# A change to a kernel

A Trainium2 kernel in Tile. Each change is traced through the code before it is run; then its result is given, and at the end why.

## The inputs

From the reference program:

~~~python
D_MODEL = 1024
BATCH = 1
SEQ = 256
DEPTH = 2
D_MIX = D_MODEL
D_POOL = D_MIX // 2
D_HGRN = D_MIX - D_POOL
POOL_WINDOWS = (2, 4, 8, 16)
N_POOL_GROUPS = len(POOL_WINDOWS)
POOL_GROUP_DIM = D_POOL // N_POOL_GROUPS
HGRN_HEADS = 4
HGRN_HEAD_DIM = D_HGRN // HGRN_HEADS
CHUNK = 64
D_IN = D_POOL + 4 * D_HGRN
D_FF = ((8 * D_MODEL // 3 + 127) // 128) * 128
ALPHA = (2.0 * DEPTH) ** 0.25
BETA = (8.0 * DEPTH) ** -0.25
LN_EPS = 1e-5
RMS_EPS = 1e-6
kernel_name = "macaron_pool_hgrn2_deepnorm_hybrid"
_drawn_inputs = setup_inputs
def setup_inputs(seed: int = 0) -> dict:
    key = jax.random.key(seed)
    ks = jax.random.split(key, 16)
    nrm = jax.random.normal
    f32 = jnp.float32
    x = nrm(ks[0], (BATCH, SEQ, D_MODEL), f32)
    w_in = nrm(ks[1], (DEPTH, D_MODEL, D_IN), f32) * D_MODEL ** -0.5
    pool_w = nrm(ks[2], (DEPTH, N_POOL_GROUPS, POOL_GROUP_DIM, POOL_GROUP_DIM), f32) * POOL_GROUP_DIM ** -0.5
    pool_scale = 1.0 + 0.02 * nrm(ks[3], (DEPTH, D_POOL), f32)
    lb_param = 0.5 * nrm(ks[4], (DEPTH, D_HGRN), f32)
    hgrn_norm_g = 1.0 + 0.02 * nrm(ks[5], (DEPTH, HGRN_HEAD_DIM), f32)
    w_out = nrm(ks[6], (DEPTH, D_MIX, D_MODEL), f32) * (D_MIX ** -0.5 * BETA)
    ffn1_gate = nrm(ks[7], (DEPTH, D_MODEL, D_FF), f32) * D_MODEL ** -0.5
    ffn1_up = nrm(ks[8], (DEPTH, D_MODEL, D_FF), f32) * D_MODEL ** -0.5
    ffn1_down = nrm(ks[9], (DEPTH, D_FF, D_MODEL), f32) * (D_FF ** -0.5 * BETA)
    ffn2_gate = nrm(ks[10], (DEPTH, D_MODEL, D_FF), f32) * D_MODEL ** -0.5
    ffn2_up = nrm(ks[11], (DEPTH, D_MODEL, D_FF), f32) * D_MODEL ** -0.5
    ffn2_down = nrm(ks[12], (DEPTH, D_FF, D_MODEL), f32) * (D_FF ** -0.5 * BETA)
    ln_g = 1.0 + 0.02 * nrm(ks[13], (DEPTH, 3, D_MODEL), f32)
    ln_b = 0.02 * nrm(ks[14], (DEPTH, 3, D_MODEL), f32)
    return {"x": x, "w_in": w_in, "pool_w": pool_w, "pool_scale": pool_scale, "lb_param": lb_param,
            "hgrn_norm_g": hgrn_norm_g, "w_out": w_out, "ffn1_gate": ffn1_gate, "ffn1_up": ffn1_up,
            "ffn1_down": ffn1_down, "ffn2_gate": ffn2_gate, "ffn2_up": ffn2_up, "ffn2_down": ffn2_down,
            "ln_g": ln_g, "ln_b": ln_b}
def setup_inputs(seed=0):
    import zlib
    import numpy as np
    out = dict(_drawn_inputs(seed))
    spreads = {}
    factors = {'pool_scale': 8.0, 'hgrn_norm_g': 8.0}
    for name, (base, spread) in spreads.items():
        noise = np.random.default_rng([zlib.crc32(name.encode()), seed]).standard_normal(out[name].shape)
        drawn = base * np.exp(spread * noise) if base else spread * noise
        out[name] = __import__('jax').numpy.asarray(drawn.astype(out[name].dtype))
    for name, factor in factors.items():
        out[name] = (out[name] * factor).astype(out[name].dtype)
    return out
~~~

## The kernel

This version passes the check below.

~~~python
from contextlib import ExitStack
import numpy as np
import concourse.bass as bass
import concourse.tile as tile
from concourse import mybir
from concourse.masks import make_identity
from concourse._compat import with_exitstack
F32 = mybir.dt.float32
F32R = mybir.dt.float32r
U8 = mybir.dt.uint8
AF = mybir.ActivationFunctionType
ALU = mybir.AluOpType
PSUM = bass.MemoryType.PSUM
P = 128
D = 1024
S = 256
DEPTH = 2
KT = D // P
DFF = 2816
GW = 256
NG = DFF // GW
NB = 5
NH = 4
ET = 1024
ALPHA = (2.0 * DEPTH) ** 0.25
LN_EPS = 1e-5
RMS_EPS = 1e-6
S32, FAR, S128, M128, M32, S8, M8, ODD = 0, 128, 224, 320, 512, 704, 832, 1024
WINDOWS = (2, 4, 8, 16)
PAD = 16
WOUT_ORDER = (4, 5, 6, 7, 0, 1, 2, 3)
TINY = 2.0 ** -60
NEG = -1e30
RAW, NW, NX, ND = 5, 8, 2, 6
AHEAD, BEHIND = 100, 400
PINNED, STARTED = 4, 4
HT = 6
WARM = 14
class Later:
    def __init__(self):
        self.clock, self.count, self.queue = 0, 0, []
    def __call__(self, slots, fn):
        self.queue.append((self.clock + slots, self.count, fn))
        self.count += 1
    def run(self, until):
        while self.queue:
            item = min(self.queue, key=lambda q: q[:2])
            if item[0] > until:
                return
            self.queue.remove(item)
            item[2]()
    def tick(self):
        self.clock += 1
        self.run(self.clock)
    def wait(self, ready):
        while not ready():
            item = min(self.queue, key=lambda q: q[:2])
            self.queue.remove(item)
            item[2]()
@with_exitstack
def trunk(ctx: ExitStack, tc: tile.TileContext, t, out: bass.AP):
    nc = tc.nc
    pool = lambda name, bufs, **kw: ctx.enter_context(tc.tile_pool(name=name, bufs=bufs, **kw))
    cp = pool("const", 1)
    rawp = pool("raw", RAW)
    wp = pool("w", NW)
    xp = pool("x", 3)
    xtp = pool("xt", 1)
    sp = pool("small", 2)
    gbp = pool("gb", 1)
    psa = pool("psa", 4, space=PSUM)
    psg = pool("psg", 4, space=PSUM)
    ctx.enter_context(tc.manual_schedule(engines={mybir.EngineType.PE}))
    later = Later()
    def scoped(name):
        p = tc.tile_pool(name=name, bufs=1, side="right", reuse_waits="tile")
        return p, p.__enter__()
    def mm3(ps, lh, ll, wh, wl, start, stop):
        nc.tensor.matmul(ps, lh, wh, start=start, stop=False)
        nc.tensor.matmul(ps, lh, wl, start=False, stop=False)
        nc.tensor.matmul(ps, ll, wh, start=False, stop=stop)
        later.tick()
    def halves(dst_h, dst_l, src):
        first = nc.scalar.copy(dst_h, src)
        return first, nc.vector.tensor_tensor(dst_l, src, dst_h.bitcast(F32), ALU.subtract)
    pinned = [0]
    class Weight:
        def __init__(self, src, ring, bufs, cuts=1):
            self.src, self.ring, self.bufs, self.cuts = src, ring, bufs, cuts
            self.uses = 2
            self.parts = None
            stream.append(self)
        def load(self):
            p = wp if self.ring == "w" else scope[0]
            older = rings.setdefault(self.ring, []) if p else None
            if p is None or len(older) >= self.bufs and older[-self.bufs].uses:
                return False
            older.append(self)
            self.raw = rawp.tile([P, ET], F32, name="raw")
            wh = p.tile([P, ET], F32R, name=self.ring + "h", bufs=self.bufs)
            wl = p.tile([P, ET], F32R, name=self.ring + "l", bufs=self.bufs)
            self.parts = (wh, wl)
            if self.cuts == 1:
                self.fetch(0)
                first, second = self.split(0)
                if position[0] < STARTED + 6:
                    tc.keep_in_program_order(first)
                if pinned[0]:
                    tc.keep_in_program_order(second)
                pinned[0] = max(0, pinned[0] - 1)
            return True
        def cut(self, c):
            return slice(c * ET // self.cuts, (c + 1) * ET // self.cuts)
        def fetch(self, c):
            nc.sync.dma_start(self.raw[:, self.cut(c)], self.src[:, self.cut(c)])
        def split(self, c):
            cs = self.cut(c)
            return halves(self.parts[0][:, cs], self.parts[1][:, cs], self.raw[:, cs])
        def used(self):
            self.uses -= 1
            if not self.uses:
                advance()
    stream, rings, scope, position = [], {}, [None], [0]
    def advance():
        with tc.high_priority(offset=-BEHIND):
            while position[0] < len(stream) and stream[position[0]].load():
                position[0] += 1
    def open_ffn():
        guard, scope[0] = scoped("ffn")
        advance()
        return guard
    def close_ffn(guard):
        scope[0] = None
        for ring in ("x", "d"):
            rings.pop(ring, None)
        guard.__exit__(None, None, None)
    x, xT = [None, None], [None, None]
    xt2 = xtp.tile([P, KT, 2, 2, P], F32R, name="xt")
    xth, xtl = (xt2[:, :, n].rearrange("p k h t -> p h k t") for n in range(2))
    place = [0, 1]
    class Transposed:
        def __init__(self, hf, nat, slots=(), cuts=(0, 4, 8)):
            self.h, self.l = xth[:, place[hf]], xtl[:, place[hf]]
            self.nat, self.cuts, self.done = nat, list(cuts), 0
            for n in slots:
                later(n, self.part)
        def part(self):
            a, b = self.cuts[0], self.cuts[1]
            pt = psg.tile([P, 4 * P], F32, name="gu").rearrange("p (k t) -> p k t", k=4)
            for k in range(a, b):
                nc.tensor.transpose(pt[:, k - a, :], self.nat[:, k * P:(k + 1) * P], ident)
            halves(self.h[:, a:b, :], self.l[:, a:b, :], pt[:, 0:b - a, :])
            self.done = b
            self.cuts.pop(0)
    def project(hf, ps, ws):
        xt = xT[hf]
        for kt in range(KT):
            later.wait(lambda: xt.done > kt)
            wh, wl = ws[kt // 2].parts
            cs = slice((kt % 2) * 512, (kt % 2) * 512 + 512)
            mm3(ps, xt.h[:, kt, :], xt.l[:, kt, :], wh[:, cs], wl[:, cs], kt == 0, kt == KT - 1)
            if kt % 2:
                ws[kt // 2].used()
    nc.scalar.preload_act_table_set("silu_and_others")
    def load_x(hf):
        x[hf] = xp.tile([P, D], F32, name="x")
        late_dma(x[hf], t["x"][hf * P:(hf + 1) * P, :])
    ident = cp.tile([P, P], F32, name="ident")
    make_identity(nc, ident)
    neghalf = cp.tile([P, NH], F32, name="neghalf")
    nc.gpsimd.memset(neghalf, -0.5)
    cumM = cp.tile([P, 2, 1024], F32R, name="cumM")
    masks = cp.tile([P, 896], U8, name="masks")
    fix = cp.tile([P, 4, PAD], F32, name="fix")
    pscale = cp.tile([P, DEPTH, 4], F32, name="pscale")
    gn = cp.tile([P, DEPTH], F32, name="gn")
    la = cp.tile([P, 512], F32, name="la")
    lm = cp.tile([P, 512], F32, name="lm")
    def late_dma(dst, src):
        tc.keep_in_program_order(nc.sync.dma_start(dst, src))
    def load_consts():
        for j in range(2):
            cm = rawp.tile([P, 1024], F32, name="raw")
            late_dma(cm, t["cumM"][:, j, :])
            nc.scalar.copy(cumM[:, j, :], cm)
        st = rawp.tile([P, 896], F32, name="raw")
        late_dma(st, t["masks"])
        nc.vector.tensor_copy(masks, st)
        late_dma(fix, t["fix"].to_broadcast([P, 4, PAD]))
        late_dma(pscale, t["pscale"])
        late_dma(gn, t["gn"])
    def load_gb(l, i):
        g = gbp.tile([P, D], F32, name="lng")
        b = gbp.tile([P, D], F32, name="lnb")
        late_dma(g, t["ln_g"][l, i:i + 1, :].to_broadcast([P, D]))
        late_dma(b, t["ln_b"][l, i:i + 1, :].to_broadcast([P, D]))
        return g, b
    def layer_norm(hf, accs, scale, gb, slots, last=False):
        z = xp.tile([P, D], F32, name="x")
        st = sp.tile([P, 2, 6], F32, name="st")
        mv = sp.tile([P, 2], F32, name="mv")
        rs = sp.tile([P, 1], F32, name="rs")
        for c in range(2):
            cs = slice(c * 512, c * 512 + 512)
            nc.vector.scalar_tensor_tensor(z[:, cs], accs[c], scale, x[hf][:, cs], ALU.mult, ALU.add)
            nc.vector.bn_stats(st[:, c, :], z[:, cs])
        nc.vector.bn_aggr(mv, st.rearrange("p a b -> p (a b)"))
        nc.vector.tensor_scalar_add(rs, mv[:, 1:2], LN_EPS / ALPHA ** 2)
        nc.gpsimd.tensor_tensor(rs, rs, neghalf[:, 0:1], ALU.pow)
        for c in range(2):
            cs = slice(c * 512, c * 512 + 512)
            nc.vector.scalar_tensor_tensor(z[:, cs], z[:, cs], mv[:, 0:1], gb[0][:, cs], ALU.subtract, ALU.mult)
            nc.vector.scalar_tensor_tensor(z[:, cs], z[:, cs], rs, gb[1][:, cs], ALU.mult, ALU.add)
            if last:
                nc.sync.dma_start(out[hf * P:(hf + 1) * P, cs], z[:, cs])
        x[hf] = z
        pinned[0] = PINNED
        if not last:
            xT[hf] = Transposed(hf, z, slots)
    class FFN:
        def __init__(self, l, w, ln_i, first=False, last=False):
            gu, dn = t["gu"][l, w], t["dn"][l, w]
            self.first, self.last, self.mixer_next = first, last, not w
            self.slots = ((16, 18), (16, 18) if w else (13, 14))
            self.accs = [None, None]
            self.gw, self.dw, self.ht = {}, {}, {}
            self.ln = (l, ln_i)
            self.gb = None
            for g in range(NG):
                self.gw[g] = []
                for kq in range(4):
                    extra = (4 * g + kq) % (NW + NX) >= NW
                    self.gw[g].append(Weight(gu[g, kq], *(("x", NX) if extra else ("w", NW)),
                                             2 if first and g == 0 else 1))
                for n in {0: [], 1: [0, 1], 2: [], NG - 1: [NG - 2, NG - 1]}.get(g, [g - 1]):
                    self.dw[n] = [Weight(dn[2 * n + i], "d", ND) for i in range(2)]
        def G(self, g, n):
            if self.turned(g):
                ps = [psg.tile([P, 2 * S], F32, name="gu") for _ in range(2)]
                for part in range(2):
                    for kt in range(KT):
                        later.wait(lambda: min(xT[0].done, xT[1].done) > kt)
                        self.columns(kt, n, part, ps[part], self.gw[g])
                        if kt % 2 and part:
                            self.gw[g][kt // 2].used()
                self.gate_turned(g, n, ps)
                return
            hf = n
            ps = psg.tile([P, 2 * GW], F32, name="gu")
            project(hf, ps, self.gw[g])
            self.gate(g, hf, ps)
        def turned(self, g):
            return 1 < g < NG - 1
        def columns(self, kt, i, part, ps, ws):
            wh, wl = ws[kt // 2].parts
            c = (kt % 2) * 512 + part * GW + i * P
            x = xt2[:, kt].rearrange("p l h t -> p (l h t)")
            nc.tensor.matmul(ps, wh[:, c:c + P], x, start=kt == 0, stop=False)
            nc.tensor.matmul(ps[:, S:2 * S], wl[:, c:c + P], x[:, 0:S], start=False, stop=kt == KT - 1)
            if kt % 2:
                later.tick()
        def gate_turned(self, g, i, ps):
            gate = scope[0].tile([P, S], F32, name="sil", bufs=2)
            h = scope[0].tile([P, S], F32, name="hn", bufs=2)
            hth = scope[0].tile([P, 2, P], F32R, name="hth", bufs=HT)
            htl = scope[0].tile([P, 2, P], F32R, name="htl", bufs=HT)
            with tc.high_priority(offset=AHEAD):
                for dst, p in zip((gate, h), ps):
                    nc.scalar.copy(dst, p[:, S:2 * S])
                    nc.vector.tensor_tensor(dst, p[:, 0:S], dst, ALU.add)
                nc.scalar.activation(gate, gate, AF.Silu)
                nc.vector.tensor_tensor(h, h, gate, ALU.mult)
                halves(hth.rearrange("p h t -> p (h t)"), htl.rearrange("p h t -> p (h t)"), h)
            self.ht[g, i] = (hth, htl)
        def gate(self, g, hf, ps):
            sil = scope[0].tile([P, GW], F32, name="sil", bufs=2)
            hn = scope[0].tile([P, GW], F32, name="hn", bufs=2)
            with tc.high_priority(offset=AHEAD):
                nc.scalar.activation(sil, ps[:, 0:GW], AF.Silu)
                nc.vector.tensor_tensor(hn, sil, ps[:, GW:2 * GW], ALU.mult)
            later(4 if (g, hf) in ((0, 0), (NG - 1, 1)) else 6, lambda: self.T(g, hf, hn))
        def start(self):
            ws = self.gw[0]
            for w in ws:
                w.load()
            position[0] = STARTED
            pinned[0] = 6
            cuts = (0, 1, 2, 4, 6, 8)
            xr = [xp.tile([P, KT // 2, S], F32, name="x") for _ in range(2)]
            arrived = lambda a, b: xr[a // 4][:, a % 4:a % 4 + b - a, :]
            for a, b in zip(cuts, cuts[1:]):
                nc.sync.dma_start(arrived(a, b), t["xT"][:, a:b, :])
                for k in range(a, b):
                    ws[k // 2].fetch(k % 2)
            for hf in range(2):
                xT[hf] = Transposed(hf, None, cuts=cuts)
            ps = [psa.tile([P, 2 * GW], F32, name="acc") for _ in range(2)]
            def split_x(n):
                a, b = cuts[n], cuts[n + 1]
                for hf in range(2):
                    halves(xT[hf].h[:, a:b, :], xT[hf].l[:, a:b, :], arrived(a, b)[:, :, hf * P:(hf + 1) * P])
                    xT[hf].done = b
            def multiply(kt):
                self.pair(kt, ws, ps)
            zero = scope[0].tile([P, 256], mybir.dt.bfloat16, name="zero")
            nc.vector.memset(zero, 0.0)
            idle = psg.tile([P, 512], F32, name="gu")[:, 0:256]
            for _ in range(WARM):
                nc.tensor.matmul(idle, zero[:, 0:P], zero, start=True, stop=True)
            with tc.manual_schedule(engines={mybir.EngineType.Activation, mybir.EngineType.DVE}):
                for what in "X0 W0 M0 X1 W1 M1 X2 W2 M2 W3 M3 X3 W4 M4 W5 M5 X4 W6 M6 W7 M7".split():
                    {"X": split_x, "W": lambda k: ws[k // 2].split(k % 2), "M": multiply}[what[0]](int(what[1]))
            for w in ws:
                w.uses = 0
            advance()
            for hf in range(2):
                self.gate(0, hf, ps[hf])
            ps = [psg.tile([P, 2 * GW], F32, name="gu") for _ in range(2)]
            for kt in range(KT):
                self.pair(kt, self.gw[1], ps)
                if kt % 2:
                    self.gw[1][kt // 2].uses = 0
                    advance()
            for hf in range(2):
                self.gate(1, hf, ps[hf])
        def pair(self, kt, ws, ps):
            wh, wl = ws[kt // 2].parts
            cs = slice((kt % 2) * 512, (kt % 2) * 512 + 512)
            for hf in range(2):
                xt = xT[hf]
                mm3(ps[hf], xt.h[:, kt, :], xt.l[:, kt, :], wh[:, cs], wl[:, cs], kt == 0, kt == KT - 1)
        def T(self, g, hf, hn):
            pt = psg.tile([P, 4 * P], F32, name="gu")[:, 0:2 * P].rearrange("p (k t) -> p k t", k=2)
            for i in range(2):
                nc.tensor.transpose(pt[:, i, :], hn[:, i * P:(i + 1) * P], ident)
            hth = scope[0].tile([P, 2, P], F32R, name="hth", bufs=HT)
            htl = scope[0].tile([P, 2, P], F32R, name="htl", bufs=HT)
            with tc.high_priority(offset=AHEAD):
                halves(hth, htl, pt)
            self.ht[g, hf] = (hth, htl)
        def D(self, g, hf):
            if self.turned(g):
                ht = [[p[:, place[hf], :] for p in self.ht[g, i]] for i in range(2)]
            else:
                later.wait(lambda: (g, hf) in self.ht)
                ht = [[p[:, i, :] for p in self.ht[g, hf]] for i in range(2)]
            if g == 0:
                self.accs[hf] = [psa.tile([P, 512], F32, name="acc") for _ in range(2)]
            if g == 4 and hf == 0:
                self.gb = load_gb(*self.ln)
                if self.first:
                    load_consts()
                    for n in range(2):
                        load_x(n)
            dw = [w.parts for w in self.dw[g]]
            for c in range(2):
                cs = slice(c * 512, c * 512 + 512)
                for i in range(2):
                    mm3(self.accs[hf][c], ht[i][0], ht[i][1], dw[i][0][:, cs], dw[i][1][:, cs],
                        g == 0 and i == 0, g == NG - 1 and i == 1)
            for w in self.dw[g]:
                w.used()
            if g == NG - 1:
                layer_norm(hf, self.accs[hf], 0.5 / ALPHA, self.gb, self.slots[hf], self.last)
        def run(self):
            G, D = self.G, self.D
            if self.first:
                self.start()
                D(0, 0)
                D(0, 1)
                G(2, 0)
                D(1, 0)
                D(1, 1)
                G(2, 1)
            else:
                G(0, 0)
                G(1, 0)
                D(0, 0)
                G(0, 1)
                D(1, 0)
                G(1, 1)
                D(0, 1)
                G(2, 0)
                D(1, 1)
                G(2, 1)
            for g in range(3, NG - 1):
                G(g, 0)
                D(g - 1, 0)
                G(g, 1)
                if g < NG - 2:
                    D(g - 1, 1)
            G(NG - 1, 0)
            D(NG - 2, 0)
            D(NG - 1, 0)
            G(NG - 1, 1)
            if self.mixer_next:
                tc.keep_in_program_order(nc.scalar.preload_act_table_set("natural_log_exp_and_others"))
            if self.first:
                with tc.high_priority(offset=-BEHIND):
                    lower_bounds()
            for g in range(NG - 3, NG):
                D(g, 1)
    def lower_bounds():
        pr = rawp.tile([P, 2, 512], F32, name="raw")
        for i in range(2):
            late_dma(pr[:, i, :], t["lb"][i:i + 1, :].to_broadcast([P, 512]))
        p0, p1 = pr[:, 0, :], pr[:, 1, :]
        m, r = la, lm
        nc.vector.tensor_tensor(m, p0, p1, ALU.max)
        for p in (p0, p1):
            nc.vector.tensor_tensor(p, p, m, ALU.subtract)
            tc.keep_in_program_order(nc.scalar.activation(p, p, AF.Exp))
        nc.vector.tensor_tensor(m, p0, p1, ALU.add)
        for c in range(4):
            cs = slice(c * P, (c + 1) * P)
            nc.vector.reciprocal(r[:, cs], m[:, cs])
        for p in (p0, p1):
            nc.vector.tensor_tensor(p, p, r, ALU.mult)
        nc.vector.tensor_tensor(p1, p0, p1, ALU.add)
        nc.vector.tensor_tensor(p1, p1, p0, ALU.subtract)
        nc.vector.tensor_scalar(p0, p1, -1.0, 1.0, ALU.mult, ALU.add)
        for dst, v in ((m, p1), (r, p0)):
            nc.vector.tensor_scalar_max(dst, v, TINY)
            nc.scalar.activation(dst, dst, AF.Ln)
            nc.vector.tensor_scalar(v, v, 0.0, NEG, ALU.is_le, ALU.mult)
            nc.vector.tensor_tensor(dst, dst, v, ALU.add)
    def log_sigmoid(dst, src, tmp):
        nc.scalar.activation(tmp, src, AF.Abs)
        nc.scalar.activation(tmp, tmp, AF.Exp, scale=-1.0)
        nc.scalar.activation(tmp, tmp, AF.Ln, bias=1.0)
        nc.vector.scalar_tensor_tensor(dst, src, 0.0, tmp, ALU.min, ALU.subtract)
    class Mixer:
        def __init__(self, l):
            self.l = l
            self.win = [[Weight(t["win"][l, b, kq], "w", NW) for kq in range(4)] for b in range(NB)]
            self.wout = {kt: Weight(t["wout"][l, kt], "w", NW) for kt in WOUT_ORDER}
        def run(self):
            return mixer(self.l, self.win, self.wout)
    def mixer(l, win, wout):
        guard, mp = scoped("mix")
        def block(b, hf):
            ps = psg.tile([P, 512], F32, name="gu")
            project(hf, ps, win[b])
            return ps
        ps_f0 = block(0, 0)
        pw = mp.tile([P, 4, P], F32, name="pw")
        late_dma(pw, t["pw"][l])
        lf, kn, qn, v, sg, u, mt = ([None, None] for _ in range(7))
        kT, qT, A256, Pm, P01 = [None, None], [None, None], [None, None], [None, None], [None]
        def mixed(hf):
            if hf:
                mt[hf] = xth[:, place[0]], xtl[:, place[0]]
            else:
                mt[hf] = [xtp.tile([P, KT, P], F32R, name=n) for n in ("mth", "mtl")]
            return mt[hf]
        def post_f(hf, ps):
            f = mp.tile([P, 512], F32, name="tA", bufs=2)
            nc.scalar.copy(f, ps)
            tmp = mp.tile([P, 512], F32, name="tB", bufs=2)
            ls = mp.tile([P, 512], F32, name="tC", bufs=2)
            log_sigmoid(ls, f, tmp)
            if l > 0:
                nc.vector.tensor_tensor(ls, ls, lm, ALU.add)
            kn[hf] = mp.tile([P, 512], F32, name="kn")
            nc.vector.tensor_tensor(f, ls, f, ALU.subtract)
            nc.scalar.activation(kn[hf], f, AF.Exp)
            if l > 0:
                nc.vector.tensor_tensor(tmp, ls, la, ALU.subtract)
                nc.vector.tensor_tensor(ls, ls, la, ALU.max)
                nc.scalar.activation(tmp, tmp, AF.Abs)
                nc.scalar.activation(tmp, tmp, AF.Exp, scale=-1.0)
                nc.scalar.activation(tmp, tmp, AF.Ln, bias=1.0)
                nc.vector.tensor_tensor(ls, ls, tmp, ALU.add)
            lh = mp.tile([P, 512], F32R, name="lh", bufs=2)
            ll = mp.tile([P, 512], F32R, name="ll", bufs=2)
            halves(lh, ll, ls)
            lf[hf] = (lh, ll)
            def go():
                kT[hf] = flip(kn[hf], "kT")
            later(13, go)
        def flip(nat, name):
            pt = psg.tile([P, NH * P], F32, name="gu").rearrange("p (k t) -> p k t", k=NH)
            for h in range(NH):
                nc.tensor.transpose(pt[:, h, :], nat[:, h * P:(h + 1) * P], ident)
            o = mp.tile([P, NH, P], F32, name=name, bufs=2)
            nc.scalar.copy(o, pt)
            return o
        def post_q(hf, ps):
            A256[hf] = mp.tile([P, NH, P], F32, name=f"A{hf}")
            q = mp.tile([P, 512], F32, name="tA", bufs=2)
            nc.scalar.activation(q, ps, AF.Copy, scale=float(P) ** -0.5)
            def go():
                qT[hf] = flip(q, "qT")
                later(5, lambda: diagonal(hf, q))
                lag = 7 + 4 * l
                for h in range(NH):
                    later(lag + 2 * h, lambda h=h: decays(hf, h))
                later(lag + 9, lambda: grams(hf, 0))
                later(lag + 14, lambda: grams(hf, 1))
                if hf == 1:
                    later(lag + 17, cross)
            later(4, go)
        def diagonal(hf, q):
            prod = mp.tile([P, NH, P], F32, name="tB", bufs=2)
            dg = sp.tile([P, NH], F32, name="dg")
            flat = prod.rearrange("p h d -> p (h d)")
            nc.vector.tensor_tensor(flat, q, kn[hf], ALU.mult)
            nc.vector.tensor_reduce(dg, prod, mybir.AxisListType.X, ALU.add)
            Pm[hf] = mp.tile([P, NH, P], F32, name="Pm", bufs=2)
            for h in range(NH):
                nc.vector.tensor_scalar_mul(Pm[hf][:, h, :], ident, dg[:, h:h + 1])
        Es = [[None, None], [None, None]]
        def blocked(a, n):
            return a.rearrange("p j (n b) -> p j n b", n=n)
        def spans():
            for off, B in ((M128, 128), (M32, 32), (M8, 8)):
                for q in range(3):
                    w, n = (3 - q) * B // 4, P // B
                    yield B, n, q, off, n * w, slice((q + 1) * B // 4, B)
                    off += n * w
        def decays(hf, h):
            lh, ll = lf[hf]
            hp, j = h // 2, h % 2
            if j == 0:
                Es[hf][hp] = mp.tile([P, 2, ODD + 64], F32, name="E", bufs=2)
            E = Es[hf][hp]
            hs = slice(h * P, (h + 1) * P)
            for c in range(2):
                pe = psa.tile([P, 512], F32, name="acc")
                cs = slice(c * 512, c * 512 + 512)
                nc.tensor.matmul(pe, lh[:, hs], cumM[:, hf, cs], start=True, stop=False)
                nc.tensor.matmul(pe, ll[:, hs], cumM[:, hf, cs], start=False, stop=True)
                nc.scalar.activation(E[:, j, cs], pe, AF.Exp)
            if j == 0:
                return
            pairs = slice(2 * hp, 2 * hp + 2)
            k, q, far = kT[hf][:, pairs, :], qT[hf][:, pairs, :], A256[hf][:, pairs, :]
            nc.gpsimd.tensor_copy(E[:, :, ODD:], q[:, :, 1::2])
            mul = lambda dst, a, b: nc.vector.tensor_tensor(dst, a, b, ALU.mult)
            e = E[:, :, S128:M128]
            mul(e, e, k[:, :, 0:96])
            for _, n, _, off, size, ts in spans():
                e = blocked(E[:, :, off:off + size], n)
                mul(e, e, blocked(q, n)[:, :, :, ts])
            e32 = blocked(E[:, :, S32:FAR], 4)
            side = (k, q)[hf]
            mul(blocked(far, 4)[:, :, :, 24:32], e32[:, :, :, 24:32], blocked(side, 4)[:, :, :, 24:32])
            mul(blocked(far, 4)[:, :, :, 0:24], blocked(E[:, :, FAR:S128], 4), blocked(side, 4)[:, :, :, 0:24])
            mul(e32[:, :, :, 0:24], e32[:, :, :, 0:24], blocked(k, 4)[:, :, :, 0:24])
            e = E[:, :, S8:M8]
            mul(e, e, k)
        def grams(hf, hp):
            E = Es[hf][hp]
            scores = Pm[hf][:, 2 * hp:2 * hp + 2, :]
            ps = {B: psa.tile([P, 2, w], F32, name="acc") for B, w in ((128, 192), (32, 192), (8, 256))}
            for B, rows, s0, t0 in ((128, 96, S128, M128), (32, P, S32, M32), (8, P, S8, M8)):
                for j in range(2):
                    nc.tensor.matmul(ps[B][0:rows, j, :], E[:, j, s0:s0 + rows], E[:, j, t0:t0 + ps[B].shape[2]],
                                     start=True, stop=True)
            first = {128: M128, 32: M32, 8: M8}
            m = 0
            for B, n, q, off, size, ts in spans():
                src = ps[B][:, :, off - first[B]:off - first[B] + size]
                if B == 128:
                    rows = slice(32 * q, 32 * q + 32)
                    nc.scalar.copy(scores[rows, :, ts], src[rows])
                else:
                    mask = blocked(masks[:, m:m + 2 * size].rearrange("p (j c) -> p j c", j=2), n)
                    nc.vector.copy_predicated(blocked(scores, n)[:, :, :, ts], mask, blocked(src, n))
                    m += 2 * size
            mask = masks[:, m:m + 128].rearrange("p (j c) -> p j c", j=2)
            nc.vector.copy_predicated(scores[:, :, 1::2], mask, ps[8][:, :, 192:256])
        def cross():
            px = psa.tile([P, NH, P], F32, name="acc")
            for h in range(NH):
                nc.tensor.matmul(px[:, h, :], A256[0][:, h, :], A256[1][:, h, :], start=True, stop=True)
            P01[0] = mp.tile([P, NH, P], F32, name="P01")
            nc.scalar.copy(P01[0], px)
        def post_v(hf, ps):
            v[hf] = mp.tile([P, 512], F32, name="v", bufs=2)
            nc.scalar.copy(v[hf], ps)
        def post_g(hf, ps):
            sg[hf] = mp.tile([P, 512], F32, name="sg", bufs=2)
            nc.scalar.activation(sg[hf], ps, AF.Silu)
            later(5, lambda: output(hf))
        def output(hf):
            po = psa.tile([P, NH, P], F32, name="acc")
            for h in range(NH):
                hs = slice(h * P, (h + 1) * P)
                nc.tensor.matmul(po[:, h, :], Pm[hf][:, h, :], v[hf][:, hs], start=True, stop=hf == 0)
                if hf == 1:
                    nc.tensor.matmul(po[:, h, :], P01[0][:, h, :], v[0][:, hs], start=False, stop=True)
            sq = mp.tile([P, NH, P], F32, name="tB", bufs=2)
            nc.scalar.activation(sq, po, AF.Square)
            ms = sp.tile([P, NH], F32, name="ms")
            nc.vector.tensor_reduce(ms, sq, mybir.AxisListType.X, ALU.add)
            nc.vector.tensor_scalar(ms, ms, 1.0 / P, RMS_EPS, ALU.mult, ALU.add)
            nc.gpsimd.tensor_tensor(ms, ms, neghalf, ALU.pow)
            y = mp.tile([P, NH, P], F32, name="y", bufs=2)
            for h in range(NH):
                nc.vector.scalar_tensor_tensor(y[:, h, :], po[:, h, :], ms[:, h:h + 1],
                                               sg[hf][:, h * P:(h + 1) * P], ALU.mult, ALU.mult)
            def go():
                mixed(hf)
                pt = psg.tile([P, NH * P], F32, name="gu").rearrange("p (k t) -> p k t", k=NH)
                for h in range(NH):
                    nc.tensor.transpose(pt[:, h, :], y[:, h, :], ident)
                mh, ml = (m[:, 4:8, :] for m in mt[hf])
                nc.scalar.activation(mh, pt, AF.Copy, scale=gn[:, l:l + 1])
                nc.vector.scalar_tensor_tensor(ml, pt, gn[:, l:l + 1], mh.bitcast(F32), ALU.mult, ALU.subtract)
                ready[hf].add(1)
            later(8, go)
        ready = [set(), set()]
        sums = {}
        def post_u(hf, ps):
            un = mp.tile([P, 512], F32, name="u")
            nc.scalar.copy(un, ps)
            if hf == 0:
                for w in (1,) + WINDOWS[:-1]:
                    sums[w] = mp.tile([P, 4 if w < 4 else 6 - w.bit_length(), PAD + P], F32, name=f"sum{w}")
            def pooled():
                for w in sums:
                    if hf == 0:
                        nc.gpsimd.memset(sums[w][:, :, 0:PAD], 0.0)
                    else:
                        nc.gpsimd.tensor_copy(sums[w][:, :, 0:PAD], sums[w][:, :, P:P + PAD])
                pt = psg.tile([P, 4 * P], F32, name="gu").rearrange("p (k t) -> p k t", k=4)
                for g in range(4):
                    nc.tensor.transpose(pt[:, g, :], un[:, g * P:(g + 1) * P], ident)
                now = slice(PAD, PAD + P)
                nc.scalar.copy(sums[1][:, :, now], pt)
                pl = mp.tile([P, 4, P], F32, name="tB", bufs=2)
                for g, w in enumerate(WINDOWS):
                    half = sums[w // 2][:, -(4 - g):, :]
                    dst = sums[w][:, :, now] if w in sums else pl[:, g:g + 1, :]
                    nc.vector.tensor_tensor(dst, half[:, :, now], half[:, :, PAD - w // 2:PAD + P - w // 2], ALU.add)
                    mean = dst[:, 0, :]
                    if hf == 0:
                        nc.vector.tensor_tensor(mean[:, 0:PAD], mean[:, 0:PAD], fix[:, g, :], ALU.mult)
                    nc.vector.scalar_tensor_tensor(pl[:, g, :], mean, 1.0 / w, sums[1][:, g, now], ALU.mult, ALU.subtract)
                later(9, lambda: mapped(pl))
            def mapped(pl):
                py = psg.tile([P, 4 * P], F32, name="gu").rearrange("p (k t) -> p k t", k=4)
                for g in range(4):
                    nc.tensor.matmul(py[:, g, :], pw[:, g, :], pl[:, g, :], start=True, stop=True)
                for g in range(4):
                    mh, ml = (m[:, g, :] for m in mt[hf])
                    sc = pscale[:, l, g:g + 1]
                    nc.scalar.activation(mh, py[:, g, :], AF.Copy, scale=sc)
                    nc.vector.scalar_tensor_tensor(ml, py[:, g, :], sc, mh.bitcast(F32), ALU.mult, ALU.subtract)
                ready[hf].add(0)
            later(5, pooled)
        post_f(0, ps_f0)
        post_q(0, block(1, 0))
        post_f(1, block(0, 1))
        post_q(1, block(1, 1))
        for b, post in ((2, post_v), (3, post_g), (4, post_u)):
            for hf in range(2):
                ps = block(b, hf)
                if (b, hf) == (3, 0):
                    tc.keep_in_program_order(nc.scalar.preload_act_table_set("silu_and_others"))
                post(hf, ps)
        gb = load_gb(l, 1)
        for hf in range(2):
            if hf == 1:
                later.wait(lambda: all(len(r) == 2 for r in ready))
                guard.__exit__(None, None, None)
                guard = open_ffn()
            accs = [psa.tile([P, 512], F32, name="acc") for _ in range(2)]
            for n, kt in enumerate(WOUT_ORDER):
                later.wait(lambda: kt // 4 in ready[hf])
                wh, wl = wout[kt].parts
                for c in range(2):
                    cs = slice(c * 512, c * 512 + 512)
                    mm3(accs[c], mt[hf][0][:, kt, :], mt[hf][1][:, kt, :], wh[:, cs], wl[:, cs],
                        n == 0, n == KT - 1)
                wout[kt].used()
            if hf == 0:
                place.reverse()
            layer_norm(hf, accs, 1.0 / ALPHA, gb, (15, 17) if hf else (13, 15))
        return guard
    phases = []
    for l in range(DEPTH):
        phases += [FFN(l, 0, 0, first=l == 0), Mixer(l), FFN(l, 1, 2, last=l == DEPTH - 1)]
    guard, scope[0] = scoped("ffn")
    for n, phase in enumerate(phases):
        if isinstance(phase, Mixer):
            close_ffn(guard)
            guard = phase.run()
        else:
            phase.run()
    close_ffn(guard)
def _constants():
    i = np.arange(P)
    s, tt = i[:, None], i[None, :]
    side = lambda q: (s > tt) & (s < (tt // q + 1) * q)
    parts, masks = {}, []
    for B in (128, 32, 8):
        q, parts[B] = B // 4, []
        for a in range(3):
            cols = i[i % B >= (a + 1) * q][None, :]
            ref = cols // B * B + (a + 1) * q
            parts[B].append((s >= ref) & (s <= cols))
            if B < 128:
                masks += 2 * [(s // B == cols // B) & (s % B // q == a)]
    masks += 2 * [s + 1 == i[None, 1::2]]
    cum = np.zeros((P, 2, 1024), np.float32)
    for hf, far in enumerate((s > tt, s <= tt)):
        last = i % 32 >= 24
        cum[:, hf] = np.concatenate([np.where(last, far, side(8)), far[:, ~last], side(32)[:, 0:96]]
                                    + parts[128] + parts[32] + [side(2)] + parts[8], axis=1)
    masks = np.concatenate(masks, axis=1).astype(np.float32)
    w = np.array(WINDOWS, np.float32)[None, :, None]
    count = np.minimum(np.arange(1, PAD + 1, dtype=np.float32), w)
    return cum, masks, w / count
def _layout(inputs):
    a = {k: np.asarray(v) for k, v in inputs.items()}
    def gu(gate, up):
        both = np.stack([gate, up], axis=2).reshape(DEPTH, KT // 2, 2, P, 2, NG, GW)
        return both.transpose(0, 5, 1, 3, 2, 4, 6).reshape(DEPTH, NG, KT // 2, P, ET)
    w_in = a["w_in"].reshape(DEPTH, KT // 2, 2, P, NB, 512)[:, :, :, :, [2, 1, 3, 4, 0]]
    cum, masks, fix = _constants()
    return {
        "x": a["x"].reshape(S, D),
        "xT": a["x"].reshape(S, KT, P).transpose(2, 1, 0),
        "gu": np.stack([gu(a["ffn1_gate"], a["ffn1_up"]), gu(a["ffn2_gate"], a["ffn2_up"])], axis=1),
        "dn": np.stack([a["ffn1_down"], a["ffn2_down"]], axis=1).reshape(DEPTH, 2, DFF // P, P, D),
        "win": w_in.transpose(0, 4, 1, 3, 2, 5).reshape(DEPTH, NB, KT // 2, P, ET),
        "wout": a["w_out"].reshape(DEPTH, KT, P, D),
        "pw": a["pool_w"].transpose(0, 2, 1, 3),
        "pscale": a["pool_scale"].reshape(DEPTH, 4, P).transpose(2, 0, 1),
        "lb": a["lb_param"],
        "gn": a["hgrn_norm_g"].T,
        "ln_g": a["ln_g"],
        "ln_b": a["ln_b"],
        "cumM": cum,
        "masks": masks,
        "fix": fix,
    }
def kernel(**inputs):
    import concourse.bacc as bacc
    from concourse.bass_utils import run_bass_kernel_spmd
    nc = bacc.Bacc("TRN2", target_bir_lowering=False, num_devices=1, dynamic_dma_scratch_size=1024)
    arrays, aps = {}, {}
    for name, v in _layout(inputs).items():
        v = np.ascontiguousarray(v)
        arrays[f"in_{name}"] = v
        aps[name] = nc.dram_tensor(f"in_{name}", v.shape, mybir.dt.from_np(v.dtype), kind="ExternalInput").ap()
    out = nc.dram_tensor("out_0", (S, D), F32, kind="ExternalOutput").ap()
    with tile.TileContext(nc) as tc:
        trunk(tc, aps, out)
    r = run_bass_kernel_spmd(nc, [arrays], core_ids=[0])
    return np.asarray(r.results[0]["out_0"]).reshape(1, S, D)
~~~

## The check

Each version is built for the chip and then run in the instruction-level simulator with its race detector on. The run must end, and the outputs must be finite and agree with the reference within bounds. A version can fail by a data race, a semaphore race, a deadlock, NaN or inf, wrong values, a read of memory that it has not written, or a refusal by the build. The simulator fills memory that was never written with NaN and refuses most reads of bytes that still belong to an earlier tile. Tile gives a tile its slot at its first write; tiles of one tag take their slots in the order in which the code first writes them, while other ready work may be reordered; a deadlock over slots is found when the kernel is built. The race detector takes semaphore waits and drains, with what follows from them, as order. Queue order serves between TensorE's matmuls and transposes, except in the row-tile case below; on another engine it does not order a compute instruction's write after an earlier compute instruction's read, whatever the distance. It also counts as data races, when nothing orders them, two engines on one PSUM bank and 32-partition quadrant, reads included; two matmuls from different row tiles of one tiling mode into one bank and quadrant; and two Pool instructions in which different Q7 cores both read or both write the same 16 partitions, the cores being counted from each operand's start partition. A wait on an engine's compute instruction covers its earlier compute instructions. Most reads of SBUF or PSUM bytes last written under another tensor's name are refused, padding included.

## Change 1, to the kernel above

~~~diff
--- before.py
+++ after.py
@@ -234,31 +234,37 @@
                                              2 if first and g == 0 else 1))
                 for n in {0: [], 1: [0, 1], 2: [], NG - 1: [NG - 2, NG - 1]}.get(g, [g - 1]):
                     self.dw[n] = [Weight(dn[2 * n + i], "d", ND) for i in range(2)]
-        def G(self, g, n):
-            if self.turned(g):
-                ps = [psg.tile([P, 2 * S], F32, name="gu") for _ in range(2)]
-                for part in range(2):
-                    for kt in range(KT):
-                        later.wait(lambda: min(xT[0].done, xT[1].done) > kt)
-                        self.columns(kt, n, part, ps[part], self.gw[g])
-                        if kt % 2 and part:
-                            self.gw[g][kt // 2].used()
-                self.gate_turned(g, n, ps)
-                return
-            hf = n
+        def G(self, g, hf):
             ps = psg.tile([P, 2 * GW], F32, name="gu")
             project(hf, ps, self.gw[g])
             self.gate(g, hf, ps)
+        def GT(self, g):
+            ps = [[psg.tile([P, 2 * S], F32, name="gu") for _ in range(2)] for _ in range(2)]
+            n = 0
+            for lo in range(2):
+                w = S if lo else 2 * S
+                blocks = [[0], [1]] if lo else [[0, 1]]
+                for block in blocks:
+                    for kt in range(KT):
+                        later.wait(lambda: min(xT[0].done, xT[1].done) > kt)
+                        weight = self.gw[g][kt // 2]
+                        for i in block:
+                            for part in range(2):
+                                c = (kt % 2) * 512 + part * GW + i * P
+                                x = xt2[:, kt].rearrange("p l h t -> p (l h t)")
+                                nc.tensor.matmul(ps[i][part][:, 2 * S - w:], weight.parts[lo][:, c:c + P], x[:, 0:w],
+                                                 start=kt == 0 and not lo, stop=kt == KT - 1 and lo == 1)
+                                n += w
+                                if n >= 3 * 512:
+                                    n -= 3 * 512
+                                    later.tick()
+                        if kt % 2 and block == [1]:
+                            weight.uses = 1
+                            weight.used()
+                    if lo:
+                        self.gate_turned(g, block[0], ps[block[0]])
         def turned(self, g):
             return 1 < g < NG - 1
-        def columns(self, kt, i, part, ps, ws):
-            wh, wl = ws[kt // 2].parts
-            c = (kt % 2) * 512 + part * GW + i * P
-            x = xt2[:, kt].rearrange("p l h t -> p (l h t)")
-            nc.tensor.matmul(ps, wh[:, c:c + P], x, start=kt == 0, stop=False)
-            nc.tensor.matmul(ps[:, S:2 * S], wl[:, c:c + P], x[:, 0:S], start=False, stop=kt == KT - 1)
-            if kt % 2:
-                later.tick()
         def gate_turned(self, g, i, ps):
             gate = scope[0].tile([P, S], F32, name="sil", bufs=2)
             h = scope[0].tile([P, S], F32, name="hn", bufs=2)
@@ -363,15 +369,14 @@
             if g == NG - 1:
                 layer_norm(hf, self.accs[hf], 0.5 / ALPHA, self.gb, self.slots[hf], self.last)
         def run(self):
-            G, D = self.G, self.D
+            G, GT, D = self.G, self.GT, self.D
             if self.first:
                 self.start()
                 D(0, 0)
                 D(0, 1)
-                G(2, 0)
+                GT(2)
                 D(1, 0)
                 D(1, 1)
-                G(2, 1)
             else:
                 G(0, 0)
                 G(1, 0)
@@ -380,13 +385,11 @@
                 D(1, 0)
                 G(1, 1)
                 D(0, 1)
-                G(2, 0)
+                GT(2)
                 D(1, 1)
-                G(2, 1)
             for g in range(3, NG - 1):
-                G(g, 0)
+                GT(g)
                 D(g - 1, 0)
-                G(g, 1)
                 if g < NG - 2:
                     D(g - 1, 1)
             G(NG - 1, 0)
~~~

### Trace

1. The diff, hunk by hunk.
 - `G(self, g, hf)` loses its turned branch. It now allocates one "gu" tile, projects and gates.
 - New `GT(g)` allocates four "gu" tiles from `psg`. It runs a `lo=0` pass over all four (512 columns each), then a `lo=1` pass per `i` (256 columns each), and ticks once per 1536 columns.
 - `columns` is removed; its two matmuls and its tick move into `GT`.
 - In `run`, each pair `G(g,0)`/`G(g,1)` with g = 2..9 becomes one `GT(g)` ahead of the D calls: first FFN, other FFNs, and the loop.

2. Arithmetic of `GT`. The old code issued `wh` times all 512 columns of `x` into `ps`, then `wl` times `x[:, 0:S]` into `ps[:, S:2*S]`. The new code with `lo=0` has `w = 512`, slice `[:, 0:]`, x columns 0:512. With `lo=1` it has `w = 256`, slice `[:, 256:]`, x columns 0:256. The operands match: `weight.parts[0]` is `wh`, `parts[1]` is `wl`. The column `c` is the same, with a maximum of 512+256+128+128 = 1024, inside `ET`.

3. Accumulation flags. `start` holds only at `kt == 0 and not lo`, over the tile's full 512 columns, so each tile's bank gets one clearing matmul. The Trainium skill states that `first_mm` clears the bits of a whole bank; each of the four tiles has a bank to itself (2 x 256 x 4 = 2048 bytes), so no group clears another. `stop` falls on the last `lo=1` matmul. The values are right.

4. Weight release. A turned weight starts with `uses = 2`; `weight.uses = 1` then `used()` reaches 0 once, at odd `kt` of block `[1]` in `lo=1`, after its last read. Does holding four weights longer starve the rings? The "w" and "x" rings hold 8 + 2 = 10 and a group takes 4, so two groups fit and the next is partly loaded. For "d", `GT(3)` precedes `D(2)` and `ND = 6` holds three groups. That closes.

5. PSUM capacity. `psa` has 4 bufs and `psg` has 4, one bank each, which is all 8 banks. `GT` takes every `psg` slot. The four tiles get their slots at `kt = 0`, `lo = 0`: matmuls 1 to 4 write ps[0][0], ps[0][1], ps[1][0], ps[1][1]. Their last readers are in `gate_turned`, called only after a `lo=1` block. So from matmul 1 until the end of block `[0]` of `lo=1` (matmul 48 of 64), no slot is given back. Question: does anything else on the PE write a "gu" tile in that window?

6. Candidates are callbacks fired by `later.tick()` or `later.wait`: `Transposed.part`, `FFN.T`, and the mixer's flips. `T` does `pt = psg.tile([P, 4 * P], F32, name="gu")` and transposes into it, so it takes this very tag. `gate` queues it with `later(4 if (g, hf) in ((0, 0), (NG - 1, 1)) else 6, ...)`.

7. First FFN. `start` ends with `gate(1, 0)` and `gate(1, 1)`, both queued at clock C+6. `D(0,0)` runs 4 `mm3`, so 4 ticks; `D(0,1)` runs 4 more. Both `T` calls fire in `D(0,1)` at its second tick, before `GT(2)`. The `T(0,*)` calls, queued before the 16 ticks of the second `pair` loop, are already done. `GT(2)` finds the queue empty, and so do `GT(3)` to `GT(9)`, since `gate_turned` queues nothing. This FFN is clear.

8. Second FFN (layer 0, w = 1), the other branch. Order: `G(0,0) G(1,0) D(0,0) G(0,1) D(1,0) G(1,1) D(0,1) GT(2) D(1,1)`. Let C be the clock when `G(1,1)` ends. `gate(1, 1, ps)` queues `T(1,1)` at C+6, since (1, 1) is not one of the two exceptions.

 `D(0,1)` needs `(0, 1) in self.ht`. `T(0,1)` was queued before `D(1,0)` (4 ticks) and `G(1,1)` (8 ticks), so it has run, and the wait pops nothing. `D(0,1)` then makes 2 x 2 `mm3` calls, so the clock is C+4 when `GT(2)` begins.

9. Inside `GT(2)`. `later.wait` on `xT` returns at once, because `G(0,1)` and `G(1,1)` already needed `done = 8` of half 1, and `G(0,0)` that of half 0. Ticks: n reaches 1536 after matmul 3, clock C+5, nothing due. Matmul 4 ends `kt = 0`, and all four tiles are now written. Matmuls 5 and 6 (`kt = 1`, i = 0) bring n to 1536 again, clock C+6. `run` does not return, since item time C+6 is not greater than C+6, so `T(1,1)` is issued here, between matmuls 6 and 7.

10. What that transpose needs. It is the first write of a fifth live "gu" tile. Earlier "gu" tiles, that of `G(1,1)` included, have already given their slots to the four `GT` tiles, so the oldest slot to come free is one of those four. Its release depends on `gate_turned(2, 0, ...)`, which reads sums finished only by `lo=1` matmuls later on the PE.

 Could the PE run those matmuls first? `tc.manual_schedule(engines={mybir.EngineType.PE})` covers the whole trunk, so the PE keeps the written order. The transpose waits for the gate, the gate for matmul 48, and matmul 48 stands behind the transpose. Raising the priority of the gate does not change that cycle.

11. Was the removed order free of it? Old `G(2,0)` took two "gu" tiles, and `T(1,1)`, firing inside it, took a third. With four slots it fitted. The change removes exactly that spare room.

12. Remaining places. The `sil` and `hn` tags with 2 bufs serve the two `gate_turned` calls one after the other. `hth` and `htl` have 6 bufs; two live groups hold 4. The matmul operands are the same F32R SBUF tiles as before, written by `halves`. No new name is read before its write.

13. Weighing. The values, flags and weight rings hold. The cycle over `psg` slots in the second FFN does not depend on timing: the callback position is fixed by tick counts, and the PE order is fixed. It is met while the kernel is being scheduled, before any data moves. The forecast is a deadlock over slots.

Verdict before the run: it deadlocks (chance of passing: 3 in 100).

### Result

The version deadlocked.

~~~text
DeadlockException: Deadlock detected!
Tile gu_3234 (needed by I-3235, InstMatmult from kernel.py::341) is waiting for a slot of tag 'gu' (without tag= or offset=, a tile's tag is its name) of pool 'psg' (bufs=4); all of that tag's slots are held by gu_3224, gu_3225, gu_3226, gu_3227.
Tile xh_3300 (needed by I-3303, InstTensorCopy from kernel.py::84) is waiting for a slot of tag 'xh' (without tag= or offset=, a tile's tag is its name) of pool 'ffn' (bufs=2); all of that tag's slots are held by xh_2947, xh_2953.
Tile wh_3332 (needed by I-3335, InstTensorCopy from kernel.py::84) is waiting for a slot of tag 'wh' (without tag= or offset=, a tile's tag is its name) of pool 'w' (bufs=8); all of that tag's slots are held by wh_3081, wh_3093, wh_3105, wh_3117, wh_3153, wh_3165, wh_3189, wh_3201.
Tile raw_3449 (needed by I-3452, InstDMACopy from kernel.py::115) is waiting for a slot of tag 'raw' (without tag= or offset=, a tile's tag is its name) of pool 'raw' (bufs=5); all of that tag's slots are held by raw_3299, raw_3309, raw_3331, raw_3341, raw_3439.
If the tiles on a line above must be live at the same time, raise bufs= for their tag or give some of them another tag.
  line 753, in kernel: with tile.TileContext(nc) as tc:
~~~

## Trying a fix

Steps 8 to 10 found it: gu_3234, needed by I-3235, is the `T(1, 1)` transpose; gu_3224 to gu_3227 are `GT(2)`'s four tiles. The xh, wh and raw lines are loads waiting behind the stopped PE. The transpose can be issued before `GT(2)`.

~~~diff
--- before.py
+++ after.py
@@ -386,4 +386,5 @@
                 G(1, 1)
                 D(0, 1)
+                later.wait(lambda: (1, 1) in self.ht)
                 GT(2)
                 D(1, 1)
~~~

The added wait issues `T(1, 1)` before any `GT(2)` tile is written, so its slot can be returned without a later matmul. Both halves of `xT` are already complete, and turned gates queue nothing. The early `hth` tile joins at most three others, within six. The weight rings still hold two groups. A hidden fault in later scheduling remains possible, since this run stopped before the later phases, but the counts leave room. Chance of passing: 88 in 100.

The patched version passed the check.

The pass confirms that issuing `T(1, 1)` ahead of the four tiles removes the cycle and that no later fault stopped the build or run; the patched version was not run on a chip. The patch cures the fault for the check and keeps every `GT`. It gives up only the two ticks of matmuls that separated `D(0, 1)` from the transpose. Adding (1, 1) to the pairs that `gate` delays by 4 is another place, untested.

## Why change 1 failed

The rule comes from the code and the message: a tile whose first write has a fixed place on the PE cannot wait for a slot that only later PE work can release. Before the change, a turned `G` held at most two of the four "gu" slots, so a callback inside it found room. `GT` holds all four from its fourth matmul until the first gate, so no callback that opens a "gu" tile may fall due in that stretch.

On a chip. The build stops while the instructions are being ordered, so no program exists and nothing reaches a chip.

The trace in hindsight. Steps 8 to 10 decided it: C+4 on entering `GT(2)`, ticks after matmuls 3 and 6, and the transpose placed between matmuls 6 and 7.

Step 12 is false in "two live groups hold 4". At the tail `D(8,1)`, `D(9,1)` and `D(10,1)` come last, so the two tiles each of groups 8 and 9 and the tile of (10, 0) are live together. That makes five `hth` tiles, which still fits `HT = 6`; `T(10,1)` is issued only after the matmuls of `D(8,1)`.

The list in step 6 is short: the mixer's `pooled`, `mapped` and the `go` inside `output` also take "gu" tiles, but all of them have run before the next FFN begins.

The first result bears out that priority on the gate does not break the cycle. That the first FFN is clear agrees with a recount and with the pass of the patched version, which adds no wait there; the message itself does not name the FFN.

To carry over. When a change makes one routine hold every slot of a PSUM tag, list the deferred callbacks that take the same tag and count the ticks to see whether one fires before the routine's first release on a fixed-order engine.
